# A change to a kernel

A Trainium2 kernel in raw Bass. Each change is traced through the code before it is run; then its result is given, and at the end why.

## The inputs

From the reference program:

~~~python
D_MODEL = 4096
BATCH = 1
SEQ = 256
DEPTH = 1
HEAD_DIM = 128
N_HEADS_A = D_MODEL // (2 * HEAD_DIM)
N_KV_A = N_HEADS_A // 4
GROUP_A = N_HEADS_A // N_KV_A
N_HEADS_B = D_MODEL // (2 * HEAD_DIM)
CMP_LEN = 32
CMP_STRIDE = 16
CMP_HIDDEN = 256
SEL_LEN = 64
TOP_N = 16
WIN = 512
DILATIONS = ((128, 1), (512, 4), (2048, 16))
BLK = 128
SEL_CHUNK = 32
ROPE_THETA = 10000.0
EPS = 1e-6
FORCE_BONUS = 1e4
NEG = -1e30
C_IN = (2 * N_HEADS_A * HEAD_DIM + 3 * N_HEADS_A + 6 * N_KV_A * HEAD_DIM
        + 4 * N_HEADS_B * HEAD_DIM)
kernel_name = "hymba_nsa_dilated_hybrid_block"
_drawn_inputs = setup_inputs
def setup_inputs(seed: int = 0) -> dict:
    key = jax.random.key(seed)
    ks = jax.random.split(key, 14)
    f32 = jnp.float32
    x = jax.random.normal(ks[0], (BATCH, SEQ, D_MODEL), f32)
    offset = jax.random.randint(ks[1], (BATCH, 1), 0, 1024, dtype=jnp.int32)
    positions = (offset + jnp.arange(SEQ, dtype=jnp.int32)[None, :]).astype(jnp.int32)
    pre_norm_w = 1.0 + 0.05 * jax.random.normal(ks[2], (DEPTH, D_MODEL), f32)
    post_norm_w = 1.0 + 0.05 * jax.random.normal(ks[3], (DEPTH, D_MODEL), f32)
    w_in = jax.random.normal(ks[4], (DEPTH, D_MODEL, C_IN), f32) * D_MODEL ** -0.5
    b_gate = 0.01 * jax.random.normal(ks[5], (DEPTH, 3 * N_HEADS_A), f32)
    cmp_pe_k = 0.1 * jax.random.normal(ks[6], (DEPTH, CMP_LEN, HEAD_DIM), f32)
    cmp_pe_v = 0.1 * jax.random.normal(ks[7], (DEPTH, CMP_LEN, HEAD_DIM), f32)
    cmp_wk1 = jax.random.normal(ks[8], (DEPTH, CMP_LEN * HEAD_DIM, CMP_HIDDEN), f32) * (CMP_LEN * HEAD_DIM) ** -0.5
    cmp_wk2 = jax.random.normal(ks[9], (DEPTH, CMP_HIDDEN, HEAD_DIM), f32) * CMP_HIDDEN ** -0.5
    cmp_wv1 = jax.random.normal(ks[10], (DEPTH, CMP_LEN * HEAD_DIM, CMP_HIDDEN), f32) * (CMP_LEN * HEAD_DIM) ** -0.5
    cmp_wv2 = jax.random.normal(ks[11], (DEPTH, CMP_HIDDEN, HEAD_DIM), f32) * CMP_HIDDEN ** -0.5
    mix_width = (N_HEADS_A + N_HEADS_B) * HEAD_DIM
    w_out = jax.random.normal(ks[12], (DEPTH, mix_width, D_MODEL), f32) * mix_width ** -0.5
    return {"x": x, "positions": positions, "pre_norm_w": pre_norm_w, "post_norm_w": post_norm_w,
            "w_in": w_in, "b_gate": b_gate, "cmp_pe_k": cmp_pe_k, "cmp_pe_v": cmp_pe_v,
            "cmp_wk1": cmp_wk1, "cmp_wk2": cmp_wk2, "cmp_wv1": cmp_wv1, "cmp_wv2": cmp_wv2,
            "w_out": w_out}
def setup_inputs(seed=0):
    import zlib
    import numpy as np
    out = dict(_drawn_inputs(seed))
    spreads = {}
    factors = {'b_gate': 25.285, 'cmp_pe_k': 4.866}
    for name, (base, spread) in spreads.items():
        noise = np.random.default_rng([zlib.crc32(name.encode()), seed]).standard_normal(out[name].shape)
        drawn = base * np.exp(spread * noise) if base else spread * noise
        out[name] = __import__('jax').numpy.asarray(drawn.astype(out[name].dtype))
    for name, factor in factors.items():
        out[name] = (out[name] * factor).astype(out[name].dtype)
    return out
~~~

## The kernel

This version passes the check below. Parts that the changes do not touch are left out, as marked.

~~~python
import math
from contextlib import ExitStack
import concourse.bass as bass
import numpy as np
from concourse import mybir
from concourse.alu_op_type import AluOpType as ALU
F32 = mybir.dt.float32
F32R = mybir.dt.float32r
I32 = mybir.dt.int32
ACT = mybir.ActivationFunctionType
AX = mybir.AxisListType
P = 128
D_MODEL, SEQ, HEAD = 4096, 256, 128
TILES = SEQ // P
KB = D_MODEL // P
PAIRS = KB // 2
NC = 512
GROUPS = 4
HPG = 4
N_HEADS = 16
N_GATE = 3 * N_HEADS
CMP_LEN, CMP_STRIDE, CMP_HIDDEN = 32, 16, 256
N_CMP = SEQ // CMP_STRIDE - 1
CMP_PAD = 16
ROW_STEP = 32
SCALE = HEAD ** -0.5
EPS = 1e-6
NEG = -1e30
ROPE_THETA = 10000.0
RAW_SLOTS, SPLIT_SLOTS, LEAD = 4, 4, 3
HELD = 6
WARM_UP = 9
_SIZES = [2048, 2048, N_GATE] + [512] * 6 + [2048] * 4
QA, ZA, GA, KC, VC, KSL, VSL, KW, VW, QB, KBC, VB, ZB = [sum(_SIZES[:i]) for i in range(13)]
C_KSL, C_VSL = 0, 1
C_KC, C_VC, C_VW = 2, 3, 4
C_KW, C_CMP, C_QA0 = 5, 6, 7
STARTERS = 2
C_A = 8
C_B = C_A + 2 * GROUPS - 1
C_OUT = C_B + 4 * GROUPS
N_OUT = D_MODEL // NC
FILL_KSL, FILL_HIDDEN, FILL_GATE, FILL_KW, FILL_KC, FILL_VC, FILL_A = 4, 6, 7, (8, 10), 9, 11, 12
FILLS_A, FILLS_FINAL = 11, 2
FILL_B = FILL_A + GROUPS * (FILLS_A + FILLS_FINAL) - FILLS_FINAL
FILLS_B = FILLS_FINAL + 2 + 2 + 3
FILL_LAST = FILL_B + GROUPS * FILLS_B
UNITS_A, UNITS_B = 7, 3
UNIT_B = GROUPS * UNITS_A
UNITS = [(0, 0, 4), (1, 0, 2), (1, 2, 2)]
XT_PIECES = [(0, 2), (2, 4)] + [(k, k + 4) for k in range(4, KB, 4)]
VECTOR_PIECES = [[(0, 1024), (1024, 2048), (2048, 3072), (3072, 3584), (3584, 4096)],
                 [(1536, 2048), (2048, 3072), (3072, 4096)]]
TENSOR_PIECES = [(0, 512), (512, 1024), (1024, 1536)]
TRANSFERS = sum(len(v) for v in VECTOR_PIECES) + len(TENSOR_PIECES)
MASK_COLS = 128 + 384 + 384
CONST_COLS = MASK_COLS + 2 * CMP_PAD + TILES + 64 + 2 * CMP_LEN + N_GATE + 1
def beside(n, j):
    return 2 * n + j
def build(nc, x, x_t, positions, norm_cols, consts, w_in, w1, w2, post_w, w_out, out):
    ctx = ExitStack()
    with ctx:
        at = [1152]
        def sb(name, shape, dt=F32, offset=None):
            size = 4 * math.prod(shape[1:])
            where = at[0] if offset is None else offset
            if offset is None:
                at[0] += (size + 31) // 32 * 32
            t = nc.alloc_sbuf_tensor_at(name, shape, dt, offset=where)
            return t, where
        x_parts, _ = sb("x_parts", [P, KB, 2, SEQ], F32R)
        x_hi, x_lo = x_parts[:, :, 0, :], x_parts[:, :, 1, :]
        mix_t, region = sb("mix_t", [P, KB, SEQ])
        xt_raw, _ = sb("xt_raw", [P, KB, SEQ], offset=region)
        flat, _ = sb("flat", [P, CMP_LEN, 2, 2, GROUPS * CMP_PAD], F32R, offset=region)
        y, _ = sb("y", [P, TILES, D_MODEL], offset=region)
        raw, _ = sb("raw", [P, RAW_SLOTS, 2, NC])
        w_parts, _ = sb("w_parts", [P, 2, SPLIT_SLOTS, 2, NC], F32R)
        w_hi, w_lo = w_parts[:, 0, :, :, :], w_parts[:, 1, :, :, :]
# ... lines 80 to 110 left out
        at[0] = vc_off + 4 * GROUPS * HPG * HEAD
# ... lines 112 to 127 left out
        norm_w, _ = sb("norm_w", [P, KB])
# ... lines 129 to 132 left out
        def const(width):
            nonlocal col
            col += width
            return cst[:, col - width:col]
        ident = const(P)
        causal, dilated = const(384), const(384)
# ... lines 139 to 144 left out
        def psum(name, shape):
            return ctx.enter_context(nc.psum_tensor(name, shape, F32))
        acc = psum("acc", [P, 2, TILES, NC])
        scores = psum("scores", [P, NC])
        trans = psum("trans", [P, NC])
        heads = psum("heads", [P, TILES, NC])
        sum_banks = [heads[:, 0, :], heads[:, 1, :], scores[:, :]]
        diag = rot[:, 0, 0:P]
        def sem(name):
            return ctx.enter_context(nc.semaphore(name))
        raw_landed = [sem(f"raw_landed{i}") for i in range(RAW_SLOTS)]
        norm_landed = sem("norm_landed")
        first_landed = sem("first_landed")
        first_hi = sem("first_hi")
        first_ready = sem("first_ready")
        zeros_ready = sem("zeros_ready")
        consts_landed = sem("consts_landed")
        masks_landed = sem("masks_landed")
        w2_landed = sem("w2_landed")
        xt_landed = [sem(f"xt_landed{i}") for i in range(len(XT_PIECES))]
        gate_landed = sem("gate_landed")
        xres_landed = sem("xres_landed")
        wpost_landed = [sem(f"wpost_landed{i}") for i in range(2)]
        hi_ready = sem("hi_ready")
        lo_ready = sem("lo_ready")
        weights_used = sem("weights_used")
        xhi_ready = sem("xhi_ready")
        x_ready = sem("x_ready")
        mixhi_ready = sem("mixhi_ready")
# ... lines 174 to 195 left out
        squares_done = sem("squares_done")
        squares_added = sem("squares_added")
# ... lines 198 to 226 left out
        block = ctx.enter_context(nc.Block())
        w_in_v = w_in.rearrange("(k p) c -> p k c", p=P)
        w1_v = w1.rearrange("(k p) c -> p k c", p=P)
        w_out_v = w_out.rearrange("(k p) c -> p k c", p=P)
        x_v = x.rearrange("(t p) d -> p t d", p=P)
        xt_v = x_t.rearrange("(k p) t -> p k t", p=P)
        out_v = out.rearrange("(t p) d -> p t d", p=P)
        def lag(v):
            return not isinstance(v, int) or v > 0
        def starter(n, j):
            return STARTERS * n + j
        @block.sync
        def _(sp):
            def load_pair(src, c, n, col, width=NC):
                first = sp.snap(col) if not isinstance(col, int) else col
                if lag(16 * c + n - RAW_SLOTS + 1):
                    sp.wait_ge(lo_ready, 16 * c + (n - RAW_SLOTS + 1))
                sp.dma_start(raw[:, n % RAW_SLOTS, :, 0:width],
                             src[:, 2 * n:2 * n + 2, bass.ds(first, width)]
                             ).then_inc(raw_landed[n % RAW_SLOTS], 16)
            def load_chunk(src, c, col, width=NC, start=0):
                for n in range(start, PAIRS):
                    load_pair(src, c, n, col, width)
            sp.dma_start(raw[:, 0, 0, :], w_in_v[:, 0, KSL:KSL + NC]).then_inc(first_landed, 16)
            sp.dma_start(raw[:, 0, 1, :], w_in_v[:, 1, KSL:KSL + NC]).then_inc(raw_landed[0], 16)
            for n in range(PAIRS):
                for i, (a, b) in enumerate(XT_PIECES):
                    if i > 0 and 2 * n < a <= 2 * n + 2:
                        sp.dma_start(xt_raw[:, a:b, :], xt_v[:, a:b, :]).then_inc(xt_landed[i], 16)
                for j, first in enumerate((KSL, VSL)):
                    p = starter(n, j)
                    slot = p % RAW_SLOTS
                    if p == 0:
                        continue
                    if p >= RAW_SLOTS:
                        sp.wait_ge(lo_ready, p - RAW_SLOTS + 1)
                    sp.dma_start(raw[:, slot, :, :], w_in_v[:, 2 * n:2 * n + 2, first:first + NC]
                                 ).then_inc(raw_landed[slot], 16)
                if n == 3:
                    sp.dma_start(cst[:, MASK_COLS:], consts[:, MASK_COLS:]).then_inc(consts_landed, 16)
                    sp.dma_start(pos_i[:, :], positions).then_inc(consts_landed, 16)
            sp.dma_start(cst[:, 0:MASK_COLS], consts[:, 0:MASK_COLS]).then_inc(masks_landed, 16)
            sp.dma_start(gate_raw[:, :, :], w_in_v[:, :, GA:GA + N_GATE]).then_inc(gate_landed, 16)
            sp.dma_start(w2_sb[:, :, :, :], w2).then_inc(w2_landed, 16)
            load_chunk(w_in_v, C_KC, KC)
            load_chunk(w_in_v, C_VC, VC)
            load_chunk(w_in_v, C_VW, VW)
            for n in range(PAIRS):
                for j, (src, first) in enumerate(((w_in_v, KW), (w1_v, 0))):
                    at = 16 * C_KW + beside(n, j)
                    sp.wait_ge(lo_ready, at - RAW_SLOTS + 1)
                    sp.dma_start(raw[:, at % RAW_SLOTS, :, :], src[:, 2 * n:2 * n + 2, first:first + NC]
                                 ).then_inc(raw_landed[at % RAW_SLOTS], 16)
            load_chunk(w_in_v, C_QA0, QA)
            with sp.Fori(0, GROUPS - 1) as g:
                load_chunk(w_in_v, C_A + 2 * g, ZA + NC * g)
                load_chunk(w_in_v, C_A + 1 + 2 * g, QA + NC + NC * g)
            load_chunk(w_in_v, C_B - 1, ZA + NC * (GROUPS - 1))
            with sp.Fori(0, GROUPS) as g:
                load_chunk(w_in_v, C_B + 4 * g, QB + NC * g)
                load_chunk(w_in_v, C_B + 1 + 4 * g, KBC + NC * g)
                load_chunk(w_in_v, C_B + 2 + 4 * g, VB + NC * g)
# ... lines 289 to 294 left out
            def load_residual(col):
                first = sp.snap(col) if not isinstance(col, int) else col
                for t in range(TILES):
                    sp.dma_start(x_tok[:, t, bass.ds(first, NC)], x_v[:, t, bass.ds(first, NC)]
                                 ).then_inc(xres_landed, 16)
            def load_post(j, c, col):
                first = sp.snap(col)
                sp.wait_ge(acc0_free, c - 1)
                sp.wait_ge(acc1_free, c - 1)
                sp.dma_start(wpost[:, j, :], post_w[0:1, bass.ds(first, NC)].broadcast_to([P, NC])
                             ).then_inc(wpost_landed[j], 16)
# ... lines 306 to 321 left out
        def _(pool):
            for n in range(1, PAIRS):
                pool.wait_ge(squares_done, n + 1)
                if n > 1:
                    pool.wait_ge(squares_added, n - 1)
                nc.gpsimd.tensor_tensor(square_sum, square_sum, squares[n % 2], ALU.add).then_inc(squares_added, 1)
            pool.wait_ge(sumsq_done, 1)
            pool.wait_ge(x_ready, PAIRS)
            for part in range(2):
                pad = flat[:, :, :, part, :].rearrange("p l v (h c) -> p (l v) h c", c=CMP_PAD)[
                    :, :, :, CMP_PAD - 1:CMP_PAD]
                nc.gpsimd.memset(pad.bitcast(F32), 0.0).then_inc(flat_zeroed, 1)
            def rope(src, t, chunk, tile_no):
                pool.wait_ge(acc0_free if t == 0 else acc1_free, chunk + 1)
                s4 = src[:, t, :].rearrange("p (h x d) -> p h x d", h=HPG, x=2)
                r4 = rot[:, t, :].rearrange("p (h x d) -> p h x d", h=HPG, x=2)
                m4 = rot_tmp[:, :].rearrange("p (h x d) -> p h x d", h=HPG, x=2)
                sin = trig[:, 0, t, :].unsqueeze(1).broadcast_to([P, HPG, 64])
                cos = trig[:, 1, t, :].unsqueeze(1).unsqueeze(1).broadcast_to([P, HPG, 2, 64])
                nc.gpsimd.tensor_tensor(r4, s4, cos, ALU.mult).then_inc(rope_muls, 1)
                nc.gpsimd.tensor_tensor(m4[:, :, 0, :], s4[:, :, 1, :], sin, ALU.mult).then_inc(rope_muls, 1)
                nc.gpsimd.tensor_tensor(m4[:, :, 1, :], s4[:, :, 0, :], sin, ALU.mult).then_inc(rope_muls, 1)
                pool.wait_ge(rope_muls, 3 * tile_no + 3)
                nc.gpsimd.tensor_tensor(r4[:, :, 0, :], r4[:, :, 0, :], m4[:, :, 0, :], ALU.subtract
                                        ).then_inc(rope_subs, 1)
                nc.gpsimd.tensor_tensor(r4[:, :, 1, :], r4[:, :, 1, :], m4[:, :, 1, :], ALU.add
                                        ).then_inc(rope_done, 1)
                pool.wait_ge(rope_subs, tile_no + 1)
                pool.wait_ge(rope_done, tile_no + 1)
            pool.wait_ge(trig_ready, 1)
            for t in range(TILES):
                rope(tok_b, t, C_KSL, t)
            nc.gpsimd.memset(rows_c[:, :, :, :], 0.0).then_inc(rows_zeroed, 1)
            pool.wait_ge(flat_step, 2 * 6)
            nc.gpsimd.memset(gelu_rows[:, :, :, :], 0.0).then_inc(rows_zeroed, 1)
            for t in range(TILES):
                rope(tok_a, t, C_KW, 2 + t)
            pool.wait_ge(tr_done, FILL_VC + 1)
            nc.gpsimd.memset(vc[:, :, :, :], 0.0).then_inc(vc_zeroed, 1)
            for t in range(TILES):
                rope(tok_a, t, C_QA0, 4 + t)
            with pool.Fori(0, GROUPS - 1) as g:
                for t in range(TILES):
                    rope(tok_a, t, C_A + 1 + 2 * g, 6 + t + 2 * g)
            with pool.Fori(0, GROUPS) as g:
                for j in range(2):
                    for t in range(TILES):
                        rope(tok_a, t, C_B + j + 4 * g, 12 + 2 * j + t + 4 * g)
        @block.tensor
        def _(pe):
            def gemm_pair(c, n, parity, width=NC, hi=x_hi, lo=x_lo, tiles=range(TILES), ready=None, wait_banks=True,
                          at=None, late=None):
                if n == 0 and wait_banks:
                    pe.wait_ge(acc0_free, c - 1)
                    pe.wait_ge(acc1_free, c - 1)
                at = 16 * c + n if at is None else at
                if at != 0:
                    if ready is not None:
                        pe.wait_ge(ready, n + 1)
                    pe.wait_ge(lo_ready, at + 1)
                s = (n if not isinstance(at, int) else at) % SPLIT_SLOTS
                for kk in range(2):
                    k = 2 * n + kk
                    if at == 0 and kk == 0:
                        pe.wait_ge(first_ready, 2)
                    if at == 0 and kk == 1:
                        pe.wait_ge(ready, 1)
                        pe.wait_ge(lo_ready, 1)
                    for t in tiles:
                        o = acc[:, parity, t, 0:width]
                        stat_hi, stat_lo = hi[:, k, t * P:(t + 1) * P], lo[:, k, t * P:(t + 1) * P]
                        mov_hi = w_hi[:, s, kk, 0:width] if late is None else late[:, 0, kk, :]
                        mov_lo = w_lo[:, s, kk, 0:width] if late is None else late[:, 1, kk, :]
                        nc.tensor.matmul(o, stat_hi, mov_hi, start=(k == 0), stop=False)
                        nc.tensor.matmul(o, stat_hi, mov_lo, start=False, stop=False)
                        last = nc.tensor.matmul(o, stat_lo, mov_hi,
                                                start=False, stop=(k == KB - 1))
                if tiles != (0,):
                    last.then_inc(weights_used, 1)
                elif n == PAIRS - 1:
                    last.then_inc(last_tile0, 1)
            def transpose4(src, fill):
                if fill is not None:
                    pe.wait_ge(tr_free, fill)
                for b in range(4):
                    last = nc.tensor.transpose(trans[:, b * P:(b + 1) * P], src[:, b * P:(b + 1) * P], ident)
                last.then_inc(tr_done, 1)
            def rotated(t, tile_no, fill):
                pe.wait_ge(rope_done, tile_no + 1)
                transpose4(rot[:, t, :], fill)
            def unit_scores(u, unit, q_t, keys, fills):
                t, h0, nh = UNITS[u]
                pe.wait_ge(tr_free, fills)
                pe.wait_ge(scores_free, unit)
                nk = P * (t + 1)
                for i in range(nh):
                    last = nc.tensor.matmul(scores[:, i * nk:(i + 1) * nk], q_t[:, h0 + i, t * P:(t + 1) * P],
                                            keys(h0 + i, nk), start=True, stop=True)
                last.then_inc(scores_done, 1)
            def unit_transpose(slot, unit, fill):
                pe.wait_ge(probs_ready, unit + 1)
                transpose4(probs[:, slot, :], fill)
            def unit_values(u, slot, values, fill, first, last_one):
                t, h0, nh = UNITS[u]
                pe.wait_ge(tr_free, fill + 1)
                for i in range(nh):
                    for b in range(t + 1):
                        blk = i * (t + 1) + b
                        last = nc.tensor.matmul(heads[:, t, (h0 + i) * P:(h0 + i + 1) * P],
                                                probs_t[:, slot % 2, blk * P:(blk + 1) * P], values(h0 + i, b),
                                                start=(first and blk == 0), stop=(last_one and b == t),
                                                skip_group_check=True)
                return last
            def attention_a(n, c, g, fill, unit, tiles_rotated):
                if n in (1, 2):
                    t = n - 1
                    pe.wait_ge(acc0_free if t == 0 else acc1_free, c)
                    transpose4(tok_a[:, t, :], fill + t)
                if n == 3:
# ... lines 441 to 489 left out
            def final(n, fill, tiles_mixed):
                if n in (6, 10):
                    t = (n - 6) // 4
                    pe.wait_ge(mix_ready, tiles_mixed + t + 1)
                    transpose4(mixed[:, t, :], fill + t)
# ... lines 495 to 497 left out
            for n in range(PAIRS):
                for j in range(STARTERS):
                    if starter(n, j) == STARTERS * PAIRS - 2:
# ... lines 501 to 506 left out
                        last.then_inc(sumsq_done, 1)
                    gemm_pair(j, n, 1 - j, ready=x_ready, wait_banks=False, at=starter(n, j))
            pe.wait_ge(masks_landed, 16)
            for n in range(PAIRS):
                gemm_pair(C_KC, n, 1)
            for c, parity in ((C_VC, 0), (C_VW, 1)):
                for n in range(PAIRS):
                    if n in (1, 2):
                        fill = 2 * (c - C_VC) + n - 1
                        pe.wait_ge(acc0_free if n == 1 else acc1_free, c)
                        transpose4(tok_a[:, n - 1, :], fill if fill else None)
                    gemm_pair(c, n, parity)
            pe.wait_ge(flat_step, 2 * 6)
            pe.wait_ge(gatew_step, 2)
            for n in range(PAIRS):
# ... lines 522 to 532 left out
                at = 16 * C_KW + beside(n, 1)
                pe.wait_ge(lo_ready, at + 1)
                for k in (2 * n, 2 * n + 1):
                    for v in range(2):
# ... lines 537 to 583 left out
            def attention_a_chunk(c, g, fill, unit, tiles_rotated):
                for n in range(PAIRS):
                    attention_a(n, c, g, fill, unit, tiles_rotated)
                    gemm_pair(c, n, 1)
# ... lines 588 to 607 left out
            for n in range(PAIRS):
                final(n, FILL_LAST, 4 * GROUPS - 2)
                gemm_pair(C_OUT, n, 0, ready=mix_ready_pairs)
            for i in range((N_OUT - 2) // 2):
                for j in range(2):
# ... lines 613 to 616 left out
            for t in range(TILES):
                for n in range(PAIRS - HELD, PAIRS):
                    gemm_pair(C_OUT + N_OUT - 1, n, 1, tiles=(t,), late=held.get(n))
            pe.wait_ge(xres_landed, 16 * TILES * N_OUT)
            for (c, end), bank in zip(TENSOR_PIECES, sum_banks):
                nc.tensor.matmul(bank, ident, x_tok[:, 1, c:end], start=True, stop=False)
            pe.wait_ge(y_scaled, len(TENSOR_PIECES))
            pe.wait_ge(diag_ready, 1)
            for (c, end), bank in zip(TENSOR_PIECES, sum_banks):
                nc.tensor.matmul(bank, diag, y[:, 1, c:end], start=False, stop=True).then_inc(y_summed, 1)
        @block.scalar
        def _(act):
            a, b = XT_PIECES[0]
            act.dma_start(xt_raw[:, a:b, :], xt_v[:, a:b, :]).then_inc(xt_landed[0], 16)
            act.dma_start(norm_w[:, :], norm_cols).then_inc(norm_landed, 16)
            act.wait_ge(zeros_ready, 2)
            nc.scalar.activation(stat[:, 6, :], stat[:, 5, :], ACT.Copy)
            act.wait_ge(norm_landed, 16)
            def split(c, n, width=NC):
                act.wait_ge(raw_landed[n % RAW_SLOTS], 16 * (PAIRS // RAW_SLOTS * c + n // RAW_SLOTS + 1))
                if lag(16 * c + n - SPLIT_SLOTS + 1):
                    act.wait_ge(weights_used, 16 * c + (n - SPLIT_SLOTS + 1))
                nc.scalar.activation(w_hi[:, n % SPLIT_SLOTS, :, 0:width], raw[:, n % RAW_SLOTS, :, 0:width],
                                     ACT.Copy).then_inc(hi_ready, 1)
            def evacuate(c, parity, dst, scale):
                act.wait_ge(weights_used, PAIRS * (c + 1))
                nc.scalar.activation(dst, acc[:, parity, 0, :], ACT.Copy, scale=scale).then_inc(acc0_free, 1)
            def take_fill(fill, dst, src=None, scale=1.0):
                act.wait_ge(tr_done, fill + 1)
                src = trans[:, :].rearrange("p (h t) -> p h t", h=HPG) if src is None else src
                nc.scalar.activation(dst, src, ACT.Copy, scale=scale).then_inc(tr_free, 1)
            def exp_unit(u, slot, unit):
                t, h0, nh = UNITS[u]
                nk = P * (t + 1)
                act.wait_ge(max_ready, unit + 1)
                for i in range(nh):
                    p = probs[:, slot, i * nk:(i + 1) * nk]
                    last = nc.scalar.activation(p, p, ACT.Exp, bias=negmax[:, slot, i:i + 1],
                                                accum_out=den[:, slot, i:i + 1])
                last.then_inc(exp_done, 1)
            def exp_z(t, c, tile_no):
                act.wait_ge(acc0_free if t == 0 else acc1_free, c)
                nc.scalar.activation(mixed[:, t, :], tok_b[:, t, :], ACT.Exp, scale=-1.0).then_inc(ez_ready, 1)
            r0, rq0 = scl[:, 0, 0:1], scl[:, 1, 0:1]
            def square_pair(n):
                if n == 0:
                    out = square_sum
                else:
                    out = squares[n % 2]
                    if n > 2:
                        act.wait_ge(squares_added, n - 2)
                nc.scalar.activation(out, xt_raw[:, 2 * n:2 * n + 2, :], ACT.Square).then_inc(squares_done, 1)
            def x_block(n):
                for k in (2 * n, 2 * n + 1):
                    if k == 1:
                        act.wait_ge(first_landed, 16)
                        nc.scalar.activation(w_hi[:, 0, 0, :], raw[:, 0, 0, :], ACT.Copy).then_inc(first_hi, 1)
                    act.wait_ge(xt_landed[[i for i, (a, b) in enumerate(XT_PIECES) if a <= k < b][0]], 16)
                    nc.scalar.activation(x_hi[:, k, :], xt_raw[:, k, :], ACT.Copy, scale=norm_w[:, k:k + 1]
                                         ).then_inc(xhi_ready, 1)
            for p in range(STARTERS * PAIRS + LEAD):
                n = p // STARTERS
                if p == STARTERS * PAIRS + LEAD - 1:
                    act.wait_ge(stats_ready, 1)
                    act.wait_ge(weights_used, STARTERS * PAIRS - 1)
                    nc.scalar.activation(tok_b[:, 0, :], acc[:, 1, 0, :], ACT.Copy, scale=r0).then_inc(acc0_free, 1)
                if n < PAIRS and p % STARTERS == 0:
                    x_block(n)
                    if n >= 2:
                        square_pair(n)
                if p == 0:
                    act.wait_ge(raw_landed[0], 16)
                    nc.scalar.activation(w_hi[:, 0, 1, :], raw[:, 0, 1, :], ACT.Copy).then_inc(hi_ready, 1)
                else:
                    split(0, p)
                if n < 2 and p % STARTERS == 1:
                    square_pair(n)
                if p == STARTERS * PAIRS:
                    act.wait_ge(angles_ready, 1)
                    nc.scalar.activation(trig[:, :, :, :], trig[:, :, :, :], ACT.Sin).then_inc(trig_ready, 1)
                    act.wait_ge(var_ready, 1)
                    nc.scalar.activation(stat[:, 2, :], stat[:, 1, :], ACT.Sqrt).then_inc(root_done, 1)
            evacuate(C_VSL, 0, v_tok[:, 0, 0, :], r0)
            for n in range(LEAD, PAIRS + LEAD):
                split(C_KC, n)
            evacuate(C_KC, 1, tok_a[:, 0, :], r0)
            for n in range(LEAD, PAIRS + LEAD):
                split(C_VC, n)
            evacuate(C_VC, 0, tok_a[:, 0, :], r0)
            for n in range(LEAD, PAIRS + LEAD):
                split(C_VW, n)
                if n == LEAD + 1:
                    act.wait_ge(gate_landed, 16)
                    nc.scalar.activation(gate_w[:, :, 0:N_GATE], gate_raw[:, :, :], ACT.Copy).then_inc(gatew_step, 1)
            evacuate(C_VW, 1, v_tok[:, 1, 0, :], r0)
            for p in range(LEAD, 2 * PAIRS + LEAD):
# ... lines 713 to 715 left out
                if p == 2 * PAIRS + LEAD - 1:
                    act.wait_ge(weights_used, 16 * C_KW + beside(PAIRS - 1, 0) + 1)
                    nc.scalar.activation(tok_a[:, 0, :], acc[:, 0, 0, :], ACT.Copy, scale=r0).then_inc(acc0_free, 1)
                split(C_KW, p)
            for n in range(LEAD, PAIRS + LEAD):
# ... lines 721 to 762 left out
            def mixing_frame(c, tiles_mixed):
                evacuate(c - 1, 1, tok_b[:, 0, :], r0)
                for n in range(LEAD, PAIRS + LEAD):
                    split(c, n)
                    if n - LEAD in (0, 1):
                        exp_z(n - LEAD, c, tiles_mixed + n - LEAD)
                evacuate(c, 0, tok_a[:, 0, :], rq0)
# ... lines 770 to 793 left out
            def square(n, parity):
                act.wait_ge(weights_used, PAIRS * (C_OUT + n + 1))
                act.wait_ge(acc1_free, C_OUT + n)
                nc.scalar.activation(junk[:, :], acc[:, parity, 0, :], ACT.Square, accum_out=ssq[:, parity, 0:1]
                                     ).then_inc(y_square, 1)
                act.wait_ge(y_scaled, n + 1)
                act.wait_ge(y_square, n + 1)
                nc.scalar.activation(junk[:, :], acc[:, parity, 1, :], ACT.Square, accum_out=ssq[:, parity, 1:2]
                                     ).then_inc(acc1_free, 1)
            def mix_block(n):
                act.wait_ge(weights_used, PAIRS * (C_OUT - 1) + n + 1)
                act.wait_ge(tr_free, FILL_LAST + (2 if n >= PAIRS - 2 else 0))
                nc.scalar.activation(x_hi[:, 2 * n:2 * n + 2, :], mix_t[:, 2 * n:2 * n + 2, :], ACT.Copy
                                     ).then_inc(mixhi_ready, 1)
# ... lines 808 to 825 left out
            for n in (PAIRS - 2, PAIRS - 1):
                act.wait_ge(raw_landed[n % RAW_SLOTS], 16 * (PAIRS // RAW_SLOTS * (C_OUT + N_OUT - 1) + n // RAW_SLOTS + 1))
                nc.scalar.activation(held[n][:, 0, :, :], raw[:, n % RAW_SLOTS, :, :], ACT.Copy).then_inc(hi_ready, 1)
            act.wait_ge(acc1_free, C_OUT + N_OUT - 1)
            for t in range(TILES):
# ... lines 831 to 839 left out
                act.wait_ge(final_ready, 1 + t)
            nc.scalar.activation(diag, ident, ACT.Copy, scale=scl[:, 0, 1:2]).then_inc(diag_ready, 1)
            for j, ((c, end), bank) in enumerate(zip(TENSOR_PIECES, sum_banks)):
                act.wait_ge(y_summed, j + 1)
                nc.scalar.activation(y[:, 1, c:end], bank, ACT.Copy).then_inc(y_moved, 1)
                act.wait_ge(y_moved, j + 1)
                act.dma_start(out_v[:, 1, c:end], y[:, 1, c:end]).then_inc(out_done, 16)
        @block.vector
        def _(dve):
            V = nc.vector
            links = [0]
            def link(ins):
                links[0] += 1
                ins.then_inc(chain, 1)
                dve.wait_ge(chain, links[0])
            def split(c, n, width=NC):
                dve.wait_ge(hi_ready, 16 * c + n + 1)
                s = n % SPLIT_SLOTS
                V.tensor_tensor(w_lo[:, s, :, 0:width], raw[:, n % RAW_SLOTS, :, 0:width],
                                w_hi[:, s, :, 0:width].bitcast(F32), ALU.subtract).then_inc(lo_ready, 1)
            def evacuate(c, parity, dst, scale, t=1):
                dve.wait_ge(weights_used, PAIRS * (c + 1))
                V.tensor_scalar(dst, acc[:, parity, t, :], scale, None, ALU.mult
                                ).then_inc(acc0_free if t == 0 else acc1_free, 1)
            def take_fill(fill, dst):
                dve.wait_ge(tr_done, fill + 1)
                V.tensor_scalar(dst, trans[:, :].rearrange("p (h t) -> p h t", h=HPG), 1.0, None, ALU.mult
                                ).then_inc(tr_free, 1)
            def variance(sums, t=slice(0, TILES)):
                V.tensor_scalar(stat[:, 1, t], sums, 1.0 / D_MODEL, EPS, ALU.mult, ALU.add
                                ).then_inc(var_ready, 1)
            def inverse_rms(which, then, count=1, t=slice(0, TILES)):
                dve.wait_ge(root_done, which)
                link(V.reciprocal(stat[:, 3, t], stat[:, 2, t]))
                link(V.tensor_tensor(stat[:, 4, t], stat[:, 3, t], stat[:, 3, t], ALU.mult))
                link(V.scalar_tensor_tensor(stat[:, 4, t], stat[:, 4, t], -0.5, stat[:, 1, t], ALU.mult, ALU.mult))
                V.scalar_tensor_tensor(scl[:, 0, t], stat[:, 4, t], 1.5, stat[:, 3, t], ALU.add, ALU.mult
                                       ).then_inc(then, 1)
                dve.wait_ge(then, count)
            r = [scl[:, 0, t:t + 1] for t in range(TILES)]
            rq1 = scl[:, 1, 1:2]
            def first_rest(kk, ready):
                dve.wait_ge(ready, 1)
                return V.tensor_tensor(w_lo[:, 0, kk, :], raw[:, 0, kk, :], w_hi[:, 0, kk, :].bitcast(F32), ALU.subtract)
            def x_rest(n):
                for k in (2 * n, 2 * n + 1):
                    if k == 1:
                        last.then_inc(first_ready, 1)
                        first_rest(0, first_hi).then_inc(first_ready, 1)
                    dve.wait_ge(xhi_ready, k + 1)
                    last = V.scalar_tensor_tensor(x_lo[:, k, :], xt_raw[:, k, :], norm_w[:, k:k + 1],
                                                  x_hi[:, k, :].bitcast(F32), ALU.mult, ALU.subtract)
                last.then_inc(x_ready, 1)
            turn_parts, rest = [], 2 * math.pi
            for bits in (5, 14, 23):
                turn_parts.append(round(rest * 2 ** bits) / 2 ** bits)
                rest -= turn_parts[-1]
            turn_parts.append(rest)
            def angles(step):
                if step == 0:
                    link(V.tensor_copy(pos_f[:, :], pos_i[:, :]))
                if step in (1, 2):
                    for t in range(TILES):
                        link(V.tensor_scalar(trig[:, step - 1, t, :], inv_freq, pos_f[:, t:t + 1], None, ALU.mult))
                if step == 3:
# ... lines 905 to 907 left out
                if step == 4:
                    link(V.tensor_scalar(turns[:, :, :, :], turns[:, :, :, :], 1.5 * 2 ** 23, None, ALU.add))
                    link(V.tensor_scalar(turns[:, :, :, :], turns[:, :, :, :], 1.5 * 2 ** 23, None, ALU.subtract))
                if step in (5, 6, 7, 8):
                    link(V.scalar_tensor_tensor(trig[:, :, :, :], turns[:, :, :, :], -turn_parts[step - 5],
                                                trig[:, :, :, :], ALU.mult, ALU.add))
                if step == 9:
                    link(V.tensor_scalar(trig[:, 1, :, :], trig[:, 1, :, :], math.pi / 2, None, ALU.add))
                    V.tensor_scalar(trig[:, :, :, :], trig[:, :, :, :], 3.1415925, -3.1415925, ALU.min, ALU.max
                                    ).then_inc(angles_ready, 1)
            V.memset(hidden[:, :], 0.0).then_inc(zeros_ready, 1)
            V.memset(stat[:, 5, :], 0.0).then_inc(zeros_ready, 1)
            dve.wait_ge(norm_landed, 16)
            for p in range(STARTERS * PAIRS + LEAD):
                n = p // STARTERS
                if p == STARTERS * PAIRS + LEAD - 1:
                    dve.wait_ge(weights_used, STARTERS * PAIRS - 1)
                    V.tensor_scalar(tok_b[:, 1, :], acc[:, 1, 1, :], r[1], None, ALU.mult).then_inc(acc1_free, 1)
                if n < PAIRS and p % STARTERS == 0:
                    x_rest(n)
                if p == 0:
                    first_rest(1, hi_ready).then_inc(lo_ready, 1)
                else:
                    split(0, p)
                if p % STARTERS == 1:
                    if n == 6:
                        dve.wait_ge(consts_landed, 16 * 2)
                    angles(n - 6)
                if p == STARTERS * PAIRS:
                    dve.wait_ge(sumsq_done, 1)
                    variance(trans[:, 0:TILES])
                    inverse_rms(1, rms_ready)
                    V.tensor_scalar(scl[:, 1, :], scl[:, 0, :], SCALE, None, ALU.mult).then_inc(stats_ready, 1)
                    dve.wait_ge(stats_ready, 1)
            evacuate(C_VSL, 0, v_tok[:, 0, 1, :], r[1])
# ... lines 943 to 970 left out
            for n in range(LEAD, PAIRS + LEAD):
                split(C_VW, n)
                flat_rows(1, n - LEAD)
                if n - LEAD == 11:
                    dve.wait_ge(gatew_step, 1)
                    V.tensor_tensor(gate_w[:, :, N_GATE:2 * N_GATE], gate_raw[:, :, :],
                                    gate_w[:, :, 0:N_GATE].bitcast(F32), ALU.subtract).then_inc(gatew_step, 1)
                    V.tensor_tensor(fold[:, :], ident[:, 0:64], ident[:, 64:P], ALU.add).then_inc(halves_ready, 1)
            evacuate(C_VW, 1, v_tok[:, 1, 1, :], r[1])
# ... lines 980 to 985 left out
            for v in range(2):
                V.tensor_reduce(halves[:, v, :], acc[:, 1, v, :].rearrange("p (two c) -> p c two", two=2), AX.X, ALU.add
                                ).then_inc(acc0_free if v == 0 else acc1_free, 1)
            V.tensor_copy(gate_sum, scores[0:2 * N_GATE, 0:SEQ]).then_inc(gate_moved, 1)
            for n in range(LEAD, PAIRS + LEAD):
# ... lines 991 to 1030 left out
            evacuate(C_QA0, 0, tok_a[:, 1, :], rq1)
            def mask_unit(u, slot, unit, bias):
                t, h0, nh = UNITS[u]
                nk = P * (t + 1)
                b = (bias[:, 0:P] if t == 0 else bias[:, P:3 * P]).unsqueeze(1).broadcast_to([P, nh, nk])
                p = probs[:, slot, :].rearrange("p (h n) -> p h n", h=nh)
                dve.wait_ge(scores_done, unit + 1)
                V.tensor_tensor(p, scores[:, :].rearrange("p (h n) -> p h n", h=nh), b, ALU.add
                                ).then_inc(scores_free, 1)
                dve.wait_ge(scores_free, unit + 1)
                V.tensor_reduce(negmax[:, slot, 0:nh], p, AX.X, ALU.max, negate=True).then_inc(max_ready, 1)
            def normalise_unit(u, slot, unit, recips, weights=None, gate=None):
                t, h0, nh = UNITS[u]
                nk = P * (t + 1)
                p = probs[:, slot, :].rearrange("p (h n) -> p h n", h=nh)
                f = rden[:, slot, 0:nh]
                dve.wait_ge(exp_done, unit + 1)
                V.reciprocal(f, den[:, slot, 0:nh]).then_inc(recip_done, 1)
                dve.wait_ge(recip_done, recips + 1)
                if gate is not None:
                    V.tensor_tensor(weight[:, slot, 0:nh], f, gate, ALU.mult).then_inc(weight_done, 1)
                    f = weight[:, slot, 0:nh]
                    dve.wait_ge(weight_done, weights + 1)
# ... lines 1054 to 1112 left out
            def store_mixed(at, group, fill):
                if at in (6, 10):
                    t = (at - 6) // 4
                    take_fill(fill + t, mix_t[:, bass.ds(HPG * group, HPG), t * P:(t + 1) * P])
            def mixing_frame(c, group, fill):
                evacuate(c - 1, 1, tok_b[:, 1, :], r[1])
                for n in range(LEAD, PAIRS + LEAD):
                    store_mixed(n - LEAD, group, fill)
                    split(c, n)
                    mix_tile(n - LEAD, group)
                evacuate(c, 0, tok_a[:, 1, :], rq1)
# ... lines 1124 to 1142 left out
            def scale_chunk(n, parity, cols, uses):
                dve.wait_ge(weights_used, PAIRS * (C_OUT + n + 1))
                dve.wait_ge(wpost_landed[parity], 16 * uses)
                V.tensor_tensor(y[:, 1, cols], acc[:, parity, 1, :], wpost[:, parity, :], ALU.mult).then_inc(y_scaled, 1)
                dve.wait_ge(y_square, n + 1)
                V.tensor_tensor(y[:, 0, cols], acc[:, parity, 0, :], wpost[:, parity, :], ALU.mult).then_inc(acc0_free, 1)
                dve.wait_ge(acc1_free, C_OUT + n + 1)
            def mix_rest(n):
                dve.wait_ge(mixhi_ready, n + 1)
                V.tensor_tensor(x_lo[:, 2 * n:2 * n + 2, :], mix_t[:, 2 * n:2 * n + 2, :],
                                x_hi[:, 2 * n:2 * n + 2, :].bitcast(F32), ALU.subtract).then_inc(mix_ready_pairs, 1)
            for n in range(LEAD):
                mix_rest(n)
# ... lines 1156 to 1174 left out
            for n in (PAIRS - 2, PAIRS - 1):
                dve.wait_ge(hi_ready, 16 * (C_OUT + N_OUT - 1) + n + 1)
                V.tensor_tensor(held[n][:, 1, :, :], raw[:, n % RAW_SLOTS, :, :], held[n][:, 0, :, :].bitcast(F32),
                                ALU.subtract).then_inc(lo_ready, 1)
            last_cols = slice(NC * (N_OUT - 1), NC * N_OUT)
            dve.wait_ge(wpost_landed[1], 16 * (N_OUT // 2))
            dve.wait_ge(xres_landed, 16 * TILES * N_OUT)
            dve.wait_ge(ssum_done, N_OUT - 1)
            def last_stats(t):
                one = slice(t, t + 1)
                dve.wait_ge(y_square, N_OUT + t)
                link(V.tensor_tensor(stat[:, 0, one], ssum[:, one], ssq[:, 1, one], ALU.add))
                variance(stat[:, 0, one], one)
                inverse_rms(2 + t, final_ready, 1 + t, one)
            def add_residual(t, pieces):
                for c, end in pieces:
                    if end == D_MODEL:
                        V.tensor_tensor(y[:, t, last_cols], acc[:, 1, t, :], wpost[:, 1, :], ALU.mult
                                        ).then_inc(y_scaled, 1)
                        dve.wait_ge(y_scaled, N_OUT + t)
                    V.scalar_tensor_tensor(y[:, t, c:end], y[:, t, c:end], r[t], x_tok[:, t, c:end],
                                           ALU.mult, ALU.add).then_inc(y_added, 1)
# ... lines 1197 to 1215 left out
def kernel(x, positions, pre_norm_w, post_norm_w, w_in, b_gate, cmp_pe_k, cmp_pe_v,
# ... lines 1217 to 1237 left out
    t = {n: nc.dram_tensor(n, a.shape, mybir.dt.from_np(a.dtype), kind="ExternalInput").ap()
         for n, a in arrays.items()}
    out = nc.dram_tensor("out_0", (SEQ, D_MODEL), F32, kind="ExternalOutput").ap()
# ... lines 1241 to 1245 left out
~~~

## The check

Each version is built for the chip and then run in the instruction-level simulator with its race detector on. The run must end, and the outputs must be finite and agree with the reference within bounds. A version can fail by a data race, a semaphore race, a deadlock, NaN or inf, wrong values, a read of memory that it has not written, or a refusal by the build. The simulator fills memory that was never written with NaN and refuses most reads of bytes that still belong to an earlier tile. The race detector takes semaphore waits and drains, with what follows from them, as order. Queue order serves between TensorE's matmuls and transposes, except in the row-tile case below; on another engine it does not order a compute instruction's write after an earlier compute instruction's read, whatever the distance. It also counts as data races, when nothing orders them, two engines on one PSUM bank and 32-partition quadrant, reads included; two matmuls from different row tiles of one tiling mode into one bank and quadrant; and two Pool instructions in which different Q7 cores both read or both write the same 16 partitions, the cores being counted from each operand's start partition. A wait on an engine's compute instruction covers its earlier compute instructions. Most reads of SBUF or PSUM bytes last written under another tensor's name are refused, padding included.

## Change 1, to the kernel above

~~~diff
--- before.py
+++ after.py
@@ -29,7 +29,7 @@
 ROPE_THETA = 10000.0
 RAW_SLOTS, SPLIT_SLOTS, LEAD = 4, 4, 3
 HELD = 6
-WARM_UP = 9
+WARM_UP = 6
 _SIZES = [2048, 2048, N_GATE] + [512] * 6 + [2048] * 4
 QA, ZA, GA, KC, VC, KSL, VSL, KW, VW, QB, KBC, VB, ZB = [sum(_SIZES[:i]) for i in range(13)]
 C_KSL, C_VSL = 0, 1
@@ -48,7 +48,8 @@
 UNITS_A, UNITS_B = 7, 3
 UNIT_B = GROUPS * UNITS_A
 UNITS = [(0, 0, 4), (1, 0, 2), (1, 2, 2)]
-XT_PIECES = [(0, 2), (2, 4)] + [(k, k + 4) for k in range(4, KB, 4)]
+SQUARE_STEPS = [3, 4, 5] + [STARTERS * n for n in range(3, PAIRS)]
+XT_PIECES = [(0, 1), (1, 2), (2, 4)] + [(k, k + 4) for k in range(4, KB, 4)]
 VECTOR_PIECES = [[(0, 1024), (1024, 2048), (2048, 3072), (3072, 3584), (3584, 4096)],
                  [(1536, 2048), (2048, 3072), (3072, 4096)]]
 TENSOR_PIECES = [(0, 512), (512, 1024), (1024, 1536)]
@@ -154,9 +155,10 @@
             return ctx.enter_context(nc.semaphore(name))
         raw_landed = [sem(f"raw_landed{i}") for i in range(RAW_SLOTS)]
         norm_landed = sem("norm_landed")
-        first_landed = sem("first_landed")
+        first_landed = [sem(f"first_landed{i}") for i in range(STARTERS)]
         first_hi = sem("first_hi")
-        first_ready = sem("first_ready")
+        first_lo = sem("first_lo")
+        first_x_lo = sem("first_x_lo")
         zeros_ready = sem("zeros_ready")
         consts_landed = sem("consts_landed")
         masks_landed = sem("masks_landed")
@@ -247,21 +249,26 @@
             def load_chunk(src, c, col, width=NC, start=0):
                 for n in range(start, PAIRS):
                     load_pair(src, c, n, col, width)
-            sp.dma_start(raw[:, 0, 0, :], w_in_v[:, 0, KSL:KSL + NC]).then_inc(first_landed, 16)
+            sp.dma_start(raw[:, 0, 0, :], w_in_v[:, 0, KSL:KSL + NC]).then_inc(first_landed[0], 16)
             sp.dma_start(raw[:, 0, 1, :], w_in_v[:, 1, KSL:KSL + NC]).then_inc(raw_landed[0], 16)
+            a, b = XT_PIECES[1]
+            sp.dma_start(xt_raw[:, a:b, :], xt_v[:, a:b, :]).then_inc(xt_landed[1], 16)
+            sp.dma_start(raw[:, 1, 0, :], w_in_v[:, 0, VSL:VSL + NC]).then_inc(first_landed[1], 16)
+            sp.dma_start(raw[:, 1, 1, :], w_in_v[:, 1, VSL:VSL + NC]).then_inc(raw_landed[1], 16)
             for n in range(PAIRS):
-                for i, (a, b) in enumerate(XT_PIECES):
-                    if i > 0 and 2 * n < a <= 2 * n + 2:
-                        sp.dma_start(xt_raw[:, a:b, :], xt_v[:, a:b, :]).then_inc(xt_landed[i], 16)
                 for j, first in enumerate((KSL, VSL)):
                     p = starter(n, j)
                     slot = p % RAW_SLOTS
-                    if p == 0:
-                        continue
                     if p >= RAW_SLOTS:
                         sp.wait_ge(lo_ready, p - RAW_SLOTS + 1)
-                    sp.dma_start(raw[:, slot, :, :], w_in_v[:, 2 * n:2 * n + 2, first:first + NC]
-                                 ).then_inc(raw_landed[slot], 16)
+                    if n > 0:
+                        sp.dma_start(raw[:, slot, :, :], w_in_v[:, 2 * n:2 * n + 2, first:first + NC]
+                                     ).then_inc(raw_landed[slot], 16)
+                    if j == 0:
+                        continue
+                    for i, (a, b) in enumerate(XT_PIECES):
+                        if i > 1 and 2 * n < a <= 2 * n + 2:
+                            sp.dma_start(xt_raw[:, a:b, :], xt_v[:, a:b, :]).then_inc(xt_landed[i], 16)
                 if n == 3:
                     sp.dma_start(cst[:, MASK_COLS:], consts[:, MASK_COLS:]).then_inc(consts_landed, 16)
                     sp.dma_start(pos_i[:, :], positions).then_inc(consts_landed, 16)
@@ -375,25 +382,28 @@
                     pe.wait_ge(acc0_free, c - 1)
                     pe.wait_ge(acc1_free, c - 1)
                 at = 16 * c + n if at is None else at
-                if at != 0:
+                halved = isinstance(at, int) and at < STARTERS
+                if not halved:
                     if ready is not None:
                         pe.wait_ge(ready, n + 1)
                     pe.wait_ge(lo_ready, at + 1)
                 s = (n if not isinstance(at, int) else at) % SPLIT_SLOTS
                 for kk in range(2):
                     k = 2 * n + kk
-                    if at == 0 and kk == 0:
-                        pe.wait_ge(first_ready, 2)
-                    if at == 0 and kk == 1:
-                        pe.wait_ge(ready, 1)
-                        pe.wait_ge(lo_ready, 1)
+                    if halved:
+                        pe.wait_ge(xhi_ready, kk + 1)
+                        pe.wait_ge(first_hi if kk == 0 else hi_ready, at + 1)
                     for t in tiles:
                         o = acc[:, parity, t, 0:width]
                         stat_hi, stat_lo = hi[:, k, t * P:(t + 1) * P], lo[:, k, t * P:(t + 1) * P]
                         mov_hi = w_hi[:, s, kk, 0:width] if late is None else late[:, 0, kk, :]
                         mov_lo = w_lo[:, s, kk, 0:width] if late is None else late[:, 1, kk, :]
                         nc.tensor.matmul(o, stat_hi, mov_hi, start=(k == 0), stop=False)
+                        if halved and t == 0:
+                            pe.wait_ge(first_lo if kk == 0 else lo_ready, at + 1)
                         nc.tensor.matmul(o, stat_hi, mov_lo, start=False, stop=False)
+                        if halved and t == 0:
+                            pe.wait_ge(first_x_lo if kk == 0 else ready, 1)
                         last = nc.tensor.matmul(o, stat_lo, mov_hi,
                                                 start=False, stop=(k == KB - 1))
                 if tiles != (0,):
@@ -626,12 +636,11 @@
                 nc.tensor.matmul(bank, diag, y[:, 1, c:end], start=False, stop=True).then_inc(y_summed, 1)
         @block.scalar
         def _(act):
+            act.dma_start(norm_w[:, :], norm_cols).then_inc(norm_landed, 16)
             a, b = XT_PIECES[0]
             act.dma_start(xt_raw[:, a:b, :], xt_v[:, a:b, :]).then_inc(xt_landed[0], 16)
-            act.dma_start(norm_w[:, :], norm_cols).then_inc(norm_landed, 16)
             act.wait_ge(zeros_ready, 2)
             nc.scalar.activation(stat[:, 6, :], stat[:, 5, :], ACT.Copy)
-            act.wait_ge(norm_landed, 16)
             def split(c, n, width=NC):
                 act.wait_ge(raw_landed[n % RAW_SLOTS], 16 * (PAIRS // RAW_SLOTS * c + n // RAW_SLOTS + 1))
                 if lag(16 * c + n - SPLIT_SLOTS + 1):
@@ -666,11 +675,16 @@
                     if n > 2:
                         act.wait_ge(squares_added, n - 2)
                 nc.scalar.activation(out, xt_raw[:, 2 * n:2 * n + 2, :], ACT.Square).then_inc(squares_done, 1)
+            def first_split(p, kk):
+                act.wait_ge(first_landed[p] if kk == 0 else raw_landed[p], 16)
+                nc.scalar.activation(w_hi[:, p, kk, :], raw[:, p, kk, :], ACT.Copy
+                                     ).then_inc(first_hi if kk == 0 else hi_ready, 1)
             def x_block(n):
                 for k in (2 * n, 2 * n + 1):
-                    if k == 1:
-                        act.wait_ge(first_landed, 16)
-                        nc.scalar.activation(w_hi[:, 0, 0, :], raw[:, 0, 0, :], ACT.Copy).then_inc(first_hi, 1)
+                    if n == 0:
+                        first_split(0, k)
+                    if k == 0:
+                        act.wait_ge(norm_landed, 16)
                     act.wait_ge(xt_landed[[i for i, (a, b) in enumerate(XT_PIECES) if a <= k < b][0]], 16)
                     nc.scalar.activation(x_hi[:, k, :], xt_raw[:, k, :], ACT.Copy, scale=norm_w[:, k:k + 1]
                                          ).then_inc(xhi_ready, 1)
@@ -682,15 +696,13 @@
                     nc.scalar.activation(tok_b[:, 0, :], acc[:, 1, 0, :], ACT.Copy, scale=r0).then_inc(acc0_free, 1)
                 if n < PAIRS and p % STARTERS == 0:
                     x_block(n)
-                    if n >= 2:
-                        square_pair(n)
-                if p == 0:
-                    act.wait_ge(raw_landed[0], 16)
-                    nc.scalar.activation(w_hi[:, 0, 1, :], raw[:, 0, 1, :], ACT.Copy).then_inc(hi_ready, 1)
-                else:
+                if p == 1:
+                    for kk in range(2):
+                        first_split(1, kk)
+                elif p > 1:
                     split(0, p)
-                if n < 2 and p % STARTERS == 1:
-                    square_pair(n)
+                if p in SQUARE_STEPS:
+                    square_pair(SQUARE_STEPS.index(p))
                 if p == STARTERS * PAIRS:
                     act.wait_ge(angles_ready, 1)
                     nc.scalar.activation(trig[:, :, :, :], trig[:, :, :, :], ACT.Sin).then_inc(trig_ready, 1)
@@ -878,17 +890,21 @@
                 dve.wait_ge(then, count)
             r = [scl[:, 0, t:t + 1] for t in range(TILES)]
             rq1 = scl[:, 1, 1:2]
-            def first_rest(kk, ready):
-                dve.wait_ge(ready, 1)
-                return V.tensor_tensor(w_lo[:, 0, kk, :], raw[:, 0, kk, :], w_hi[:, 0, kk, :].bitcast(F32), ALU.subtract)
+            def first_rest(p, kk):
+                dve.wait_ge(first_hi if kk == 0 else hi_ready, p + 1)
+                V.tensor_tensor(w_lo[:, p, kk, :], raw[:, p, kk, :], w_hi[:, p, kk, :].bitcast(F32), ALU.subtract
+                                ).then_inc(first_lo if kk == 0 else lo_ready, 1)
             def x_rest(n):
                 for k in (2 * n, 2 * n + 1):
-                    if k == 1:
-                        last.then_inc(first_ready, 1)
-                        first_rest(0, first_hi).then_inc(first_ready, 1)
+                    if n == 0:
+                        first_rest(0, k)
+                    if k == 0:
+                        dve.wait_ge(norm_landed, 16)
                     dve.wait_ge(xhi_ready, k + 1)
                     last = V.scalar_tensor_tensor(x_lo[:, k, :], xt_raw[:, k, :], norm_w[:, k:k + 1],
                                                   x_hi[:, k, :].bitcast(F32), ALU.mult, ALU.subtract)
+                    if k == 0:
+                        last.then_inc(first_x_lo, 1)
                 last.then_inc(x_ready, 1)
             turn_parts, rest = [], 2 * math.pi
             for bits in (5, 14, 23):
@@ -917,7 +933,6 @@
                                     ).then_inc(angles_ready, 1)
             V.memset(hidden[:, :], 0.0).then_inc(zeros_ready, 1)
             V.memset(stat[:, 5, :], 0.0).then_inc(zeros_ready, 1)
-            dve.wait_ge(norm_landed, 16)
             for p in range(STARTERS * PAIRS + LEAD):
                 n = p // STARTERS
                 if p == STARTERS * PAIRS + LEAD - 1:
@@ -925,9 +940,10 @@
                     V.tensor_scalar(tok_b[:, 1, :], acc[:, 1, 1, :], r[1], None, ALU.mult).then_inc(acc1_free, 1)
                 if n < PAIRS and p % STARTERS == 0:
                     x_rest(n)
-                if p == 0:
-                    first_rest(1, hi_ready).then_inc(lo_ready, 1)
-                else:
+                if p == 1:
+                    for kk in range(2):
+                        first_rest(1, kk)
+                elif p > 1:
                     split(0, p)
                 if p % STARTERS == 1:
                     if n == 6:
~~~

### Trace

1. The hunks in order.
   - `WARM_UP` goes from 9 to 6. Its use is not in the printed lines.
   - `SQUARE_STEPS` is new. `XT_PIECES` gains a piece: (0,1), (1,2), (2,4), then fours.
   - `first_landed` becomes a list of two. `first_ready` is replaced by `first_lo` and `first_x_lo`.
   - The sync queue loads pair 0 of KSL and of VSL in halves, with xt piece 1 between them. Later xt pieces go out after the j == 1 load.
   - `gemm_pair` takes a halved path for `at` 0 and 1, with waits between its matmuls.
   - Scalar: the `norm_w` DMA goes first, the `norm_landed` wait moves into `x_block`, `first_split` is added, and squares move to `SQUARE_STEPS`.
   - Vector: `first_rest(p, kk)` serves both starters, `x_rest` raises `first_x_lo`, and the `norm_landed` wait moves.

2. Names and counts. `STARTERS = 2` stands above `SQUARE_STEPS`, and `PAIRS` is higher still. The list is 3, 4, 5, then 6, 8, ..., 30, which is 16 distinct entries, one per pair. `xt_landed` is sized by `len(XT_PIECES)`, now 10 (2 + 1 + 7). Semaphores rise by three: one xt, one more `first_landed`, and two names replacing one. The Trainium skill's overview gives 256 per core. The full list is partly left out, but what is printed is some tens. SBUF and PSUM do not grow.

3. Does every xt piece still get loaded, once, before it is needed? Piece 0 is on the scalar queue and piece 1 on sync before the loop. In the loop the test is `i > 1 and 2 * n < a <= 2 * n + 2` at j = 1. n=0 takes a=2; n=1 takes a=4; n=2 takes none; n=3 takes a=8; n=13 takes a=28. All ten are issued once. In `x_block`, k=0 picks index 0, k=1 index 1, k=2 and 3 index 2, so each wait names the right piece.

4. Could the later xt issue deadlock? Piece a=8 follows the waits for p=6 and p=7, that is `lo_ready` 3 and 4. Those come from vector steps p=2 and 3, which need x blocks 0 and 1 only. Block 4 is at p=8. In the last case, a=28 follows `lo_ready` 24 (p=27), from step p=23, while its block 14 is at p=28. The needs run backwards in p, so no cycle forms.

5. Raw slots and their semaphores. Slot 0 gets `first_landed[0]` and `raw_landed[0]`; slot 1 gets `first_landed[1]` and `raw_landed[1]`. The loop skips n=0 with `if n > 0`. p=2 goes to slot 2, p=3 to slot 3. p=4 refills slot 0 after `lo_ready >= 1`, taking `raw_landed[0]` to 32, and `split(0, 4)` waits 16*(0+1+1) = 32. p=5 gives the same for slot 1. Can the two increments on `raw_landed[0]` mix? The second DMA starts only after `lo_ready` 1. That follows `hi_ready` 1, which follows the scalar wait for 16. They cannot.
   Are the reads of the other half, `raw[:, 0, 0, :]`, done before that refill? Vector's `first_rest(0, 0)` is earlier on its engine than the `lo_ready` instruction, and a wait on an engine's compute instruction covers its earlier compute instructions. Vector itself waited on `first_hi` from scalar's read. Closed.

6. Scalar first trips. p=0: `first_split(0, 0)` waits `first_landed[0]`, raises `first_hi` to 1; then `norm_landed`, xt 0, x_hi[0], `xhi_ready` 1. Next `first_split(0, 1)` waits `raw_landed[0]`, `hi_ready` 1; xt 1; x_hi[1], `xhi_ready` 2. p=1: `first_hi` 2, `hi_ready` 2. p=2: x_block(1), `split(0, 2)`, `hi_ready` 3. So `hi_ready` still equals p+1 after step p, as vector's `split` expects. The only pre-loop wait is `zeros_ready` 2, which vector raises at once now that its own early wait has gone.

7. Is `norm_w` ever read before it lands? Scalar's first use is x_hi[0], after `act.wait_ge(norm_landed, 16)` at k == 0. Vector's first use is x_lo[0], after `dve.wait_ge(norm_landed, 16)`. The memsets and `first_rest` before these do not touch it.

8. Vector first trips. `first_rest(0, 0)` waits `first_hi` 1 and raises `first_lo` 1. x_lo[0] waits `xhi_ready` 1 and raises `first_x_lo` 1. `first_rest(0, 1)` waits `hi_ready` 1 and raises `lo_ready` 1. x_lo[1] raises `x_ready` 1. At p=1 `first_lo` and `lo_ready` reach 2. `last` at k=0 and at k=1 are different instructions, so each carries one increment. `lo_ready` keeps p+1 as before. Operands are SBUF tiles of the same shapes and dtypes as the removed lines used.

9. Tensor, `at` = 0, bank pair `acc[:, 1]`. kk=0: `xhi_ready` 1 covers x_hi[0], `first_hi` 1 covers w_hi[0,0]. `first_lo` 1 precedes the w_lo matmul, `first_x_lo` 1 the x_lo one. The t=1 matmuls use the same k and slot halves, so t=0's waits serve them. kk=1: `xhi_ready` 2, `hi_ready` 1, `lo_ready` 1, `x_ready` 1 cover the second halves. `at` = 1: `first_hi` 2, `hi_ready` 2, `first_lo` 2, `lo_ready` 2; x operands as before. Each of the four reads has its producer's count.
   Each (parity, t) is 512 fp32, one bank by the Trainium skill's PSUM page, so `start=(k == 0)` clears only its own bank.

10. Does another call wrongly take the halved path? Other starters pass `at` 2 to 31; later chunks start at 16*2 = 32. Only 0 and 1 take it.

11. Slot reuse. At p=4 scalar overwrites w_hi slot 0 after `weights_used` 1. That last matmul of `at` 0 came after the `first_lo` and `lo_ready` waits, so vector's reads of w_hi slot 0 are ordered too. Vector's w_lo overwrite follows `hi_ready` 5. For p=5, `weights_used` 2 does the same.

12. Squares. Square 0 at p=3 needs pieces for k=0,1; square 1 at p=4, k=2,3; square 2 at p=5, k=4,5 from x_block(2) at p=4; square 3 at p=6 after x_block(3). All landed on scalar's own earlier waits. `squares[1]` is rewritten by n=3 after `squares_added` 1, `squares[0]` by n=4 after 2. Pool's n=1 add waits `squares_done` 2, covering `square_sum`. At the end, square 15 comes after `split(0, 30)`, which needs `weights_used` 27 and raw pair 30 (`lo_ready` 27). The tensor side's sum sits at starter 30, with 30 uses already counted, so no cycle. The sum's own wait is left out but its count is unaltered.
   The overlay of `flat` on `xt_raw` still waits `sumsq_done` and `x_ready` 16, after every square and x_lo.

13. `WARM_UP` and the lines holding it are left out. The name suggests matmuls on the zeroed `hidden`; no printed line depends on the number. Where `squares` lies in SBUF is also left out, but all uses remain inside the starter phase.

14. Weighing. Order, counts and slots all close on printed lines. The riskiest new access is the tensor engine's read of half-ready pair 1 in slot 1, closed by `pe.wait_ge(first_hi if kk == 0 else hi_ready, at + 1)` and the matching `first_lo`/`lo_ready` wait. The residual doubt is the unseen warm-up loop. The forecast is a pass.

Verdict before the run: it passes the check (chance of passing: 90 in 100).

### Result

The version passed the check. It also gave the right result on a Trainium2 chip.

## Why change 1 passed

A near version failed with a data race:

~~~text
RaceCondition: Single-core race (core 0)
READ(xt_raw_51) without proper synchronization with prior op WRITE(xt_raw_51) that updates xt_landed4 to 16, but this READ only waited on xt_landed4 >= 0. The prior op is SDMA packets on HWDGE queue of SP (qSPDynamicHW) engines 0,1,2,3,4,5,6,7,8,9,10,11,12,13,14,15 (#13 on engine 0).
Prior Instruction I-120 :  SP DMACopy out=[dt.float32@xt_raw_51_set+2048:[[8192, 128], [256, 4], [1, 256]]] in=[dt.float32@in_x_t_set+262144:[[256, 128], [32768, 4], [1, 256]]] queue=qSPDynamicHW mode=Copy oob_is_err=True cce_op=AluOpType.bypass single_packet=False ant_dge_precooked=True  update:S[xt_landed4]+=16
[cut]
~~~

From that version to this one:

~~~diff
--- before.py
+++ after.py
@@ -49,5 +49,5 @@
 UNIT_B = GROUPS * UNITS_A
 UNITS = [(0, 0, 4), (1, 0, 2), (1, 2, 2)]
-SQUARE_STEPS = list(range(3, 11)) + [2 * n for n in range(8, PAIRS)]
+SQUARE_STEPS = [3, 4, 5] + [STARTERS * n for n in range(3, PAIRS)]
 XT_PIECES = [(0, 1), (1, 2), (2, 4)] + [(k, k + 4) for k in range(4, KB, 4)]
 VECTOR_PIECES = [[(0, 1024), (1024, 2048), (2048, 3072), (3072, 3584), (3584, 4096)],
~~~

The riskiest spot is the moved squares. `square_pair` reads `xt_raw[:, 2 * n:2 * n + 2, :]` and waits on no `xt_landed` of its own. It relies on waits that `x_block` made earlier on the scalar queue. `x_block(n)` runs at p = 2n, so square n is covered from step 2n on.

`[3, 4, 5] + [STARTERS * n for n in range(3, PAIRS)]` keeps that. Squares 0, 1 and 2 run at p = 3, 4 and 5, against x blocks at p = 0, 2 and 4. From n = 3 on, square n runs at p = 2n, after `x_block(n)` in the same trip.

The near version had `list(range(3, 11))` in front, which puts square 4 at p = 7, while `x_block(4)` comes at p = 8. Square 4 reads k = 8 and 9, in the piece (8, 12), index 4 of `XT_PIECES`.

The message names `xt_landed4` and a write at offset 2048, which is 8 * 256, with a read that "only waited on xt_landed4 >= 0". The printed text is cut before the reader's instruction, but the differing line moves only the squares, and square 4 is the only one that reads this piece before the wait in `x_block(4)`.

The deciding rule comes from the check: a compute engine's read of what a DMA on the SP queue writes needs a semaphore wait covering the write. The DMA skill page agrees that only the full 16 means the data landed. The near version on a chip: not run.

The trace in hindsight. The forecast was right. Step 12 decided it: it set each early square beside the x block whose waits cover it ("square 2 at p=5, k=4,5 from x_block(2) at p=4"), which is the margin that the near version lost. One clause of step 6 is false: the removed `dve.wait_ge(norm_landed, 16)` stood after both memsets, so vector raised `zeros_ready` just as early before the change; nothing else in the trace rests on it. Recounted: 16 distinct square steps, 10 pieces, three more semaphores, `lo_ready` 3 and 4 before piece a=8, and 27 for both waits at p=30. Step 13 rested on left-out lines for `WARM_UP` and for the place of `squares`, and step 12 on an unseen count for the tensor sum. The pass settles these for the simulator, and the chip run gave the right result.

To carry over. When work that has no wait of its own is rescheduled by a step list, check for every index that its step is not earlier than the step of the instruction on the same engine whose wait covers its data.
